# A change to a kernel

A Trainium2 kernel in Tile. Each change is traced through the code before it is run; then its result is given, and at the end why.

## The inputs

From the reference program:

~~~python
D_MODEL = 1024
BATCH = 1
SEQ = 256
DEPTH = 2
CHUNK = 64
Q_BLOCK = 128
HEAD_DIM = 64
ATTN_HEADS = D_MODEL // 128
CONV_GROUPS = D_MODEL // 256
HGRN_HEADS = D_MODEL // 256
CONV_WIDTH = 3
ATTN_W = ATTN_HEADS * HEAD_DIM
CONV_C = CONV_GROUPS * HEAD_DIM
HGRN_W = HGRN_HEADS * HEAD_DIM
D_MIX = ATTN_W + CONV_C + HGRN_W
IN_SIZES = (ATTN_W, ATTN_W, ATTN_W, ATTN_HEADS,
            CONV_C, CONV_C, CONV_C,
            HGRN_W, HGRN_W, HGRN_W, HGRN_W)
D_IN = sum(IN_SIZES)
IN_SPLITS = [int(v) for v in np.cumsum(IN_SIZES)[:-1]]
D_FF = (7 * D_MODEL) // 2
N_EXPERTS = 8
TOP_K = 2
N_DENSE = (DEPTH + 1) // 2
N_MOE = DEPTH // 2
EPS = 1e-6
FORGET_BIAS_MEAN = 3.0
MASK_VALUE = -1e30
MASK_LOG_DECAY = -1e4
TINY = 1e-30
GRID_W = 64
A_HEADS = 8
A_KV_HEADS = 2
A_GROUP = A_HEADS // A_KV_HEADS
A_HEAD_DIM = 64
AXIAL_THETA = 10000.0
B_HEADS = 8
B_QK_DIM = 32
B_V_DIM = 2 * B_QK_DIM
B_ROT_DIM = B_QK_DIM // 4
ROPE_THETA = 500000.0
C_HEADS = 8
C_Q_RANK = 384
def setup_inputs(seed=0):
    out = dict(first_inputs(seed))
    for name, value in second_inputs(seed + 1).items():
        if name != "x":
            out[name + "_2"] = value
    return out
def setup_inputs(seed=0):
    import zlib
    import numpy as np
    out = dict(_drawn_inputs(seed))
    spreads = {}
    factors = {'hgrn_lb_logits': 6.948,
     'moe_router_b': 4.407,
     'ln1_g_2': 6.103,
     'a_q_norm_2': 8.0,
     'a_k_norm_2': 8.0,
     'b_lambda_2': 5.302,
     'b_subln_2': 8.0,
     'c_q_norm_2': 8.0,
     'c_kv_norm_2': 8.0,
     'ln2_g_2': 3.248,
     'final_g_2': 2.739}
    for name, (base, spread) in spreads.items():
        noise = np.random.default_rng([zlib.crc32(name.encode()), seed]).standard_normal(out[name].shape)
        drawn = base * np.exp(spread * noise) if base else spread * noise
        out[name] = __import__('jax').numpy.asarray(drawn.astype(out[name].dtype))
    for name, factor in factors.items():
        out[name] = (out[name] * factor).astype(out[name].dtype)
    return out
~~~

## The kernel

This version passes the check below. Parts that the changes do not touch are left out, as marked.

~~~python
import math
from contextlib import ExitStack, contextmanager, nullcontext
import numpy as np
import concourse.bacc as bacc
import concourse.bass as bass
import concourse.tile as tile
from concourse import mybir
from concourse.bass_utils import run_bass_kernel_spmd
F32 = mybir.dt.float32
F32R = mybir.dt.float32r
BF16 = mybir.dt.bfloat16
I32 = mybir.dt.int32
# ... lines 13 to 17 left out
DEPTH, SEQ, D, NT = 2, 256, 1024, 2
D_FF, D_FF_2, NE, CAP = 3584, 4096, 8, 128
EPS, TINY = 1e-6, 1e-30
P = 128
# ... lines 22 to 32 left out
def pack(w, chunks, nk, k_outer=False):
    units = []
    cols = [np.concatenate([w[:, a:b] for a, b in c], axis=1) if len(c) > 1 else w[:, c[0][0]:c[0][1]]
            for c in chunks]
    ng = w.shape[0] // (nk * P)
    order = ([(c, g) for g in range(ng) for c in range(len(cols))] if k_outer
             else [(c, g) for c in range(len(cols)) for g in range(ng)])
    for c, g in order:
        u = cols[c][g * nk * P:(g + 1) * nk * P].reshape(nk, P, -1).transpose(1, 0, 2)
# ... lines 42 to 52 left out
def constants():
# ... lines 54 to 60 left out
        same = (u // (2 * m)) == (t // (2 * m))
# ... lines 62 to 70 left out
    tri8 = np.tril(np.ones((NE, NE)), -1).reshape(1, NE * NE).astype(f)
    neg = np.where(t <= u, 0.0, -1e30).astype(f)
    s = np.arange(SEQ)
# ... lines 74 to 79 left out
def layout(a):
# ... lines 81 to 91 left out
    cols.append(a["moe_router_w"][0].reshape(8, P, NE).transpose(1, 0, 2).reshape(P, 64))
    d["p_col"] = np.ascontiguousarray(np.concatenate(cols, axis=1))
    row = lambda *v: np.concatenate([x.reshape(-1) for x in v])[None, :]
    d["p_row"] = row(*[a["attn_f_bias"][l] for l in range(DEPTH)], a["moe_router_b"][0],
                     *[v for l in range(DEPTH) for v in (a["a_q_norm_2"][l], a["a_k_norm_2"][l], a["b_lambda_2"][l])],
                     d.pop("c_tri8"))
    d["p_lb"] = row(a["hgrn_lb_logits"])
# ... lines 99 to 101 left out
    for l in range(DEPTH):
# ... lines 103 to 105 left out
        d[f"w1o{l}"] = pack(a["w_out"][l], even(D, 512), 4, True)
# ... lines 107 to 111 left out
        d[f"w2br{l}"] = np.concatenate([pack(a["w_branch_2"][l, n], [c], 4) for c in even(D, 512) for n in range(3)])
        d[f"w2o{l}"] = pack(a["w_out_2"][l], even(D, 512), 4, True)
        d[f"w2f{l}"] = pack(a["w_ff1_2"][l], even(D_FF_2, 512), 4)
        d[f"w2d{l}"] = pack(a["w_ff2_2"][l], even(D, 512), 4, True)
    d["wfg"] = pack(a["ffn_w_gate"][0], even(D_FF, 512), 4)
    d["wfu"] = pack(a["ffn_w_up"][0], even(D_FF, 512), 4)
    d["wfd"] = pack(a["ffn_w_down"][0], even(D, 512), 4, True)
    for k, n in (("wmg", "moe_w_gate"), ("wmu", "moe_w_up"), ("wmd", "moe_w_down")):
        for e in range(NE):
            w = a[n][0, e]
            d[f"{k}{e}"] = pack(w, even(w.shape[1], 512), 4, k == "wmd")
# ... lines 123 to 129 stand in the diff
        self.ctx, self.tc, self.nc, self.A = ctx, tc, tc.nc, dram
        pool = lambda name, **k: ctx.enter_context(tc.tile_pool(name=name, bufs=1, **k))
        self.cp, self.xp = pool("const"), pool("xpool")
        self.wp, self.sm = pool("weights"), pool("small")
        self.plan, self.parts_of, self.on_pool, self.hold, self.skip = [], {}, False, False, 0
        self.spare, self.slow, self.pending, self.ready, self.side, self.rate, self.credit = [], None, [], {}, None, 0.0, 0.0
        self.ps, self.rows = pool("psum", space=PSUM), pool("rows")
        self.started, self.gain, self.following = None, None, ()
        self.setup()
    lb, oml, first = (), (), []
    def setup(self):
        nc, cp, A = self.nc, self.cp, self.A
        self.x = []
        for t in range(NT):
            x = self.xp.tile([P, D], F32, name=f"x{t}")
            nc.sync.dma_start(x, A["x"][t * P:(t + 1) * P, :])
            self.x.append(x)
        self.col = cp.tile([P, A["p_col"].shape[1]], F32, name="col")
# ... lines 148 to 153 left out
        n = A["p_row"].shape[1]
        self.prow = cp.tile([P, n], F32, name="row")
# ... lines 156 to 173 left out
        self.tri8 = self.prow[:, n - NE * NE:].rearrange("p (a b) -> p a b", a=NE)
    @contextmanager
    def phase(self, name, pieces=1, extra=0, probs=4, share=0.0):
        with self.tc.tile_pool(name=name, bufs=1, reuse_waits="tile") as pool, self.tc.manual_schedule(engines={PE}):
            self.pieces, self.extra, self.extra_pool, self.loads, self.probs = pieces, extra, pool, 0, probs
            self.pool_share, self.spare = share, []
            yield pool
    def unit(self, src, nk, n):
        raw = self.load(src, nk * n)
        return self.unit_parts(raw, nk, n, self.on_pool)
    def load(self, src, n):
        i = self.loads % (RAW + self.extra + len(self.spare))
        self.loads += 1
        if self.slow:
            raw = self.slow[0]
        elif i < RAW:
            raw = self.wp.tile([P, 1024], F32, name="raw", bufs=RAW)
        elif i < RAW + self.extra:
            raw = self.extra_pool.tile([P, 1024], F32, name="rawx", bufs=self.extra)
        else:
            raw = self.spare[i - RAW - self.extra]
        self.nc.sync.dma_start(raw[:, :n], src)
        return raw
# ... lines 197 to 203 stand in the diff
        cut = 0 if on_pool else int(size * (1 - self.pool_share)) // P * P
        for i, j in ((0, cut), (cut, size)) if self.pieces == 2 else ((0, size),):
            nc.scalar.activation(hi[:, i:j], raw[:, i:j], AF.Copy)
        for engine, i, j in ((nc.vector, 0, cut), (nc.gpsimd, cut, size)):
            if i < j:
                engine.tensor_sub(lo[:, i:j], raw[:, i:j], hi[:, i:j].bitcast(F32))
        return tuple(v[:, :nk * n].rearrange("p (k n) -> p k n", k=nk) for v in (hi, lo))
    def whalf(self, name, i, h, nk=4, n=512):
        if (name, i, h) in self.parts_of:
            return self.parts_of.pop((name, i, h))
        k = -(-nk // 2)
        a, b = ((0, k), (k, nk))[h]
        if (name, i, h) in self.ready:
            return self.unit_parts(self.ready.pop((name, i, h)), b - a, n, self.on_pool)
        return self.unit(self.A[name][i * P:(i + 1) * P, a * n:b * n], b - a, n)
    def follow(self, plan):
        self.plan, self.hold = list(plan)[::-1], False
        for i in range(PARTS - 1):
            self.advance()
    def advance(self, on_pool=False):
        if self.skip:
            self.skip -= 1
        elif self.plan:
            key = self.plan.pop()
            self.on_pool = on_pool
# ... lines 229 to 249 stand in the diff
        nc = self.nc
        if gain is None:
            nc.scalar.activation(dh, src, AF.Copy)
            nc.vector.tensor_sub(dl, src, dh.bitcast(F32))
        else:
            nc.scalar.activation(dh, src, AF.Copy, scale=gain)
            nc.vector.scalar_tensor_tensor(dl, src, gain, dh.bitcast(F32), op0=OP.mult, op1=OP.subtract)
    def transpose_split(self, src, X, k0, ts, gain=None):
        nc = self.nc
        n = len(src)
        p = self.psum("tp", 2).rearrange("p (k n) -> p k n", k=4)
        for i, s in enumerate(src):
            nc.tensor.transpose(p[:, i, :], s, self.ident)
        if gain is None:
            self.split(p[:, :n, :], X[0][:, k0:k0 + n, ts], X[1][:, k0:k0 + n, ts])
        else:
            for i in range(n):
                self.split(p[:, i, :], X[0][:, k0 + i, ts], X[1][:, k0 + i, ts], gain[:, i:i + 1])
# ... lines 268 to 274 left out
    def row(self, t, shape=(P, D), dt=F32):
        return self.rows.tile(list(shape), dt, name=f"row{t}", bufs=1)
    def gain_row(self, i):
        g = self.rows.tile([P, D], F32, name="gain", bufs=1)
        self.nc.scalar.dma_start(g, self.A["p_gain"][i:i + 1, :].broadcast_to([P, D]))
        return g
    def row_rms(self, src, dst, gain):
# ... lines 282 to 284 left out
        halves = [slice(i * D // 2, (i + 1) * D // 2) for i in range(2)]
        for i, c in enumerate(halves):
            nc.scalar.activation(dst[:, c], src[:, c], AF.Square, scale=D ** -0.5, accum_out=ss[:, i:i + 1])
        nc.vector.tensor_scalar(ms[:, 0:1], ss[:, 0:1], ss[:, 1:2], EPS, op0=OP.add, op1=OP.add)
        nc.gpsimd.tensor_tensor(ms[:, 1:2], ms[:, 0:1], self.nhalf[:, 0:1], op=OP.pow)
        for c in halves:
            nc.vector.scalar_tensor_tensor(dst[:, c], src[:, c], ms[:, 1:2], gain[:, c], op0=OP.mult, op1=OP.mult)
# ... lines 292 to 302 left out
    def xT(self, name="xT"):
        return tuple(self.xp.tile([P, 8, SEQ], F32R, name=name + s, bufs=1) for s in "hl")
    def norm_tile(self, t, X, gain):
        r = self.row_rms(self.x[t], self.row(t), gain)
# ... lines 307 to 311 left out
    def fetch_gain(self):
        if self.following:
            self.gain = self.gain_row(self.following[0])
    def start_norm(self):
        if self.following and self.following[1]:
            X = self.xT()
            r, out = self.norm_tile(0, X, self.gain)
            self.later(out, KN["n0"])
            self.started = X, r
    def norm_T(self, i, after=3):
        if self.started:
            (X, r0), self.started = self.started, None
        else:
            if self.gain is None:
                self.gain = self.gain_row(i)
            X = self.xT()
            r0, out = self.norm_tile(0, X, self.gain)
            out()
        r1, out = self.norm_tile(1, X, self.gain)
        self.later(out, after)
        self.gain = None
        return X, [r0, r1]
    def tok(self, t):
        return slice(t * P, (t + 1) * P)
    def gemm(self, X, name, i, nk=4, n=512, groups=2, bank=("mm", 2)):
        W = [self.wunit(name, i * groups + g, nk, n) for g in range(groups)]
        for t in range(NT):
            p = self.psum(*bank)[:, :n]
            for g in range(groups):
                self.mm(p, X, g * nk, self.tok(t), W[g], g == 0, g == groups - 1)
            yield t, p
    def later(self, fn, after=1):
        if after == 0:
            return fn()
        self.pending.append([after, fn])
    def tick(self, all_of_them=False):
        ahead = not all_of_them and not self.hold
        if ahead and not KN["pb"]:
            self.advance()
        due = []
        for p in self.pending:
            p[0] -= 1
            if p[0] <= 0 or all_of_them:
                due.append(p)
        self.pending = [p for p in self.pending if p not in due]
        for p in due:
            p[1]()
        if ahead and KN["pb"]:
            self.advance()
        if not all_of_them:
            self.credit += self.rate
            while self.side and self.credit >= 1:
                self.credit -= 1
                self.step()
    def step(self):
        if next(self.side, self) is self:
            self.side = None
    def alongside(self, steps, rate, delay=0):
        self.side, self.rate, self.credit = steps, rate, -rate * delay
    def drain(self):
        while self.side:
            self.step()
    def add_out(self, acc, t, n):
        c = slice(n * 512, (n + 1) * 512)
        self.nc.vector.tensor_add(self.x[t][:, c], acc, self.x[t][:, c])
    def out_gemm(self, Y, name, parts=((0, 1), (2, 3)), last=True, before=None):
        if last:
            self.fetch_gain()
        for qs in parts:
            W = [[self.whalf(name, q // 2 * 2 + n, q % 2) for q in qs] for n in range(2)]
            for t in range(NT):
                if before and parts[-1] == qs:
                    before(t)
                for n in range(2):
                    p = self.psum(*(("acc", 4) if last and t else ("mm", 2)))
                    for i, q in enumerate(qs):
                        self.mm(p, Y, 2 * q, self.tok(t), [W[n][i]], i == 0, i == len(qs) - 1)
                    self.add_out(p, t, n)
                if t == 0 and parts[-1] == qs and last:
                    self.start_norm()
    def ffn(self, X, pool, chunks, up_fn, down):
        acc = [[self.psum("acc", 4) for _ in range(2)] for _ in range(NT)]
        def do_down(c, H):
            W = [self.wunit(down, c * 2 + n) for n in range(2)]
            for t in range(NT):
                for n in range(2):
                    self.mm(acc[t][n], H, 0, self.tok(t), W[n], c == 0, c == chunks - 1)
                    if c == chunks - 1:
                        self.add_out(acc[t][n], t, n)
                if t == 0 and c == chunks - 1:
# ... lines 402 to 404 left out
        for c in range(chunks):
            H = tuple(pool.tile([P, 4, SEQ], F32R, name="hT" + s, bufs=2) for s in "hl")
            for t, h in up_fn(c):
                self.later(lambda t=t, h=h, H=H: self.transpose_split(
                    [h[:, i * P:(i + 1) * P] for i in range(4)], H, 0, self.tok(t)), KN["h"])
            if prev is not None:
                do_down(c - 1, prev)
            prev = H
        self.tick(True)
        do_down(chunks - 1, prev)
    def dense_ffn(self, l):
        nc = self.nc
        with self.phase(f"ffn{l}", extra=5, share=KN["pf"]) as pool:
            X, _ = self.norm_T(2 * l + 1)
# ... lines 419 to 429 left out
    def relu_ffn(self, l):
        nc = self.nc
        with self.phase(f"ff2{l}", extra=5, share=KN["pf"]) as pool:
            X, _ = self.norm_T(5 + 2 * l)
# ... lines 434 to 484 left out
    def mixer1(self, l):
        nc, ps, sm = self.nc, self.ps, self.sm
        with self.phase(f"mix{l}", pieces=2, probs=3, share=KN["pm"]) as pool:
            tl = lambda name, shape, dt=F32, bufs=1, tag=None: pool.tile(shape, dt, name=name, tag=tag or name, bufs=bufs)
            X, _ = self.norm_T(2 * l, KN["nm"])
            lfh, lfl, rk, rq, rv, dc, av, sz, sn, sf = ({} for _ in range(10))
            name = f"w1b{l}"
            szg = self.rows.tile([P, NT, 512], F32, name="gain", bufs=1)
# ... lines 493 to 530 left out
            def decay_sums():
# ... lines 532 to 536 left out
                d = sm.tile([P, NT, 8], F32, name="dc")
                nc.vector.tensor_copy(d, p)
                for t in range(NT):
                    dc[t] = d[:, t, :]
            self.later(decay_sums, KN["dc"])
# ... lines 542 to 547 left out
            Y = self.xT("yT")
            kT, qT = tl("kT", [66, 8, SEQ]), tl("qT", [66, 8, SEQ])
            def finish(y, k0, scale=None):
                g = y.rearrange("p t g d -> p (t g) d")
                self.group_rms(g, 8, pool, g)
                if scale is not None:
# ... lines 554 to 556 left out
                for t in range(NT):
                    self.later(lambda t=t: self.transpose_split(
                        [self.flat(y[:, t], 2 * i, 2 * i + 2) for i in range(2)], Y, k0, self.tok(t),
                        self.g_out[l][:, k0:k0 + 2]), KN["fin"] + t)
# ... lines 561 to 563 left out
            for which, dst, gain in ((1, kT, self.g_k[l]), (2, qT, self.gq[l])):
                for t, p in self.gemm(X, name, which):
                    n = tl("qkn", [P, 8, 66], bufs=3, tag="tok")
                    self.group_rms(p.rearrange("p (h d) -> p h d", h=8), 8, pool, n[:, :, 0:64])
                    if which == 1:
                        nc.vector.memset(n[:, :, 64:65], 1.0)
                        nc.vector.tensor_scalar(n[:, :, 65:66], dc[t].unsqueeze(2), -1.0, None, op0=OP.mult)
                    else:
                        nc.vector.tensor_copy(n[:, :, 64:65], dc[t].unsqueeze(2))
                        nc.vector.memset(n[:, :, 65:66], 1.0)
                    self.later(lambda n=n, t=t, dst=dst, gain=gain: self.heads_T(
                        dst, [n[:, h, :] for h in range(8)], t, gain[:66], 66), KN["qk"])
                if which == 1:
                    self.alongside(hgrn(), KN["rH"], KN["dH"])
# ... lines 578 to 580 left out
            self.drain()
            self.alongside(self.fox(l, pool, qT, kT, av, Y), KN["rF"], KN["dF"])
# ... lines 583 to 601 left out
            self.drain()
            self.tick(True)
# ... lines 604 to 624 left out
    def softmax_rows(self, L, nh, S, pool, sums, name="prob", scale=1.0):
        nc, sm = self.nc, self.sm
        L = L[:, :nh * S].rearrange("p (h s) -> p h s", h=nh)
        nm = sm.tile([P, 4], F32, name="nm", bufs=3)[:, :nh]
        nc.vector.tensor_reduce(nm, L, axis=AX.X, op=OP.max, negate=True)
        if scale != 1.0:
            nc.vector.tensor_scalar(nm, nm, scale, None, op0=OP.mult)
        pr = pool.tile([P, 512], F32, name=name, bufs=self.probs)[:, :nh * S].rearrange("p (h s) -> p h s", h=nh)
        for i in range(nh):
            nc.scalar.activation(pr[:, i, :], L[:, i, :], AF.Exp, bias=nm[:, i:i + 1], scale=scale,
                                 accum_out=sums[:, i:i + 1])
        return pr
    def probs_T(self, blocks, pool, k):
# ... lines 638 to 640 left out
        for i, b in enumerate(blocks):
# ... lines 642 to 648 left out
    def fox(self, l, pool, qT, kT, av, Y):
# ... lines 650 to 652 left out
        for k in range(len(steps) + 2):
            if k > 1:
# ... lines 655 to 662 left out
                if h0 + 4 // (t + 1) == 8:
                    ya = self.over_sums(o[t], sums[t], pool)
                    self.group_rms(ya, 8, pool, ya)
                    self.later(lambda ya=ya, t=t: self.transpose_split(
                        [self.flat(ya, 2 * i, 2 * i + 2) for i in range(4)], Y, 0, self.tok(t), self.g_out[l][:, 0:4]),
                        KN["ya"])
# ... lines 669 to 688 left out
    def hgrn(self, l, pool, lfh, lfl, rk, rq, rv, y_r):
        nc = self.nc
        qk, R, At, Ax = {}, {}, {}, {}
        for c in range(2):
            cs = slice(c * P, (c + 1) * P)
# ... lines 694 to 697 left out
            qk[c] = pool.tile([P, 4, P], F32, name="qkT", bufs=2)
            nc.scalar.activation(qk[c], tp, AF.Copy)
            for t in range(NT):
                E = R[c, t] = pool.tile([P, 8, P], F32, name="tree", bufs=2) if c else self.row(t, (P, 8, P))
                for half in range(2):
                    dp = self.psum("acc", 4)
                    m = self.seg[:, t + 4 * half:t + 4 * half + 4, :]
                    nc.tensor.matmul(dp, lfh[t][:, cs], m, start=True, stop=False)
                    nc.tensor.matmul(dp, lfl[t][:, cs], m, start=False, stop=True)
                    nc.scalar.activation(E[:, 4 * half:4 * half + 4, :], dp.rearrange("p (k n) -> p k n", k=4),
                                         AF.Exp)
                x = 0 if t == 0 else 7
                nc.vector.tensor_mul(E[:, x, :], E[:, x, :], qk[c][:, 2 if t == 0 else 1, :])
                for j in range(7):
                    for up in range(2):
                        v = lambda a: a.rearrange("p (b u m) -> p b u m", u=2, m=1 << j)[:, :, up, :]
                        e = v(E[:, j + 1 - t, :])
                        nc.vector.tensor_mul(e, e, v(qk[c][:, t if up else 2 + t, :]))
                yield
        for c in range(2):
            At[c] = pool.tile([P, 4, P], F32, name="At", bufs=2)
            Ax[c] = pool.tile([P, 2, P], F32, name="Ax", bufs=2)
            for jj in range(-1, 7, 2):
                for h in range(2):
                    hs = slice(64 * h, 64 * h + 64)
                    lp = self.psum("acc", 4).rearrange("p (j t n) -> p j t n", j=2, t=2)
                    for j in (jj, jj + 1):
                        for t in range(NT):
                            a, b = ((qk[c][hs, 2 + t, :], qk[c][hs, t, :]) if j < 0
# ... lines 727 to 737 left out
            for h in range(2):
                hs = slice(64 * h, 64 * h + 64)
                xp = self.psum("tp", 2)[:, :P]
                nc.tensor.matmul(xp, R[c, 0][hs, 0, :], R[c, 1][hs, 7, :], start=True, stop=True)
                nc.scalar.activation(Ax[c][:, h, :], xp, AF.Copy)
            yield
        o = [self.psum("acc", 4)[:, :256].rearrange("p (h d) -> p h d", h=4) for _ in range(NT)]
        for i in range(4):
            c, h = divmod(i, 2)
            v = slice(i * 64, (i + 1) * 64)
# ... lines 748 to 753 left out
    def moe(self, l):
        nc, sm, A = self.nc, self.sm, self.A
        with self.phase("moe", extra=8, share=KN["pe"]) as pool:
            spare = self.ahead.tile([P, 4, D], F32, name="spare", tag="qT", bufs=1)
            self.spare = [spare[:, i, :] for i in range(4)]
# ... lines 759 to 761 left out
            X, h = self.norm_T(2 * l + 1, KN["n1"])
            H, gate, pos = {}, {}, {}
            most, most_i = (pool.tile([P, 1], t, name=n) for n, t in (("most", F32), ("mosti", I32)))
            lg, gates = (pool.tile([P, NT, NE], F32, name=n) for n in ("lg", "gates"))
            mask = pool.tile([P, NT, NE], BF16, name="mask")
            small = lambda name, shape: pool.tile(shape, F32, name=name, bufs=2)
            def route():
                w = pool.tile([P, 8, 2, NE], F32R, name="wrouter")
                self.split(self.w_router, w[:, :, 0, :], w[:, :, 1, :])
                for t in range(NT):
                    p = self.psum("tp", 2)
                    for k in range(8):
                        a, b = (v[:, k, self.tok(t)] for v in X)
                        nc.tensor.matmul(p[:, :2 * NE], a, w[:, k].rearrange("p a e -> p (a e)"), start=k == 0, stop=False)
                        nc.tensor.matmul(p[:, :NE], b, w[:, k, 0, :], start=False, stop=k == 7)
                    nc.vector.tensor_add(lg[:, t], p[:, :NE], self.prow[:, 16:24])
                    nc.vector.tensor_add(lg[:, t], lg[:, t], p[:, NE:2 * NE])
                    others = lg[:, t].unsqueeze(2).to_broadcast([P, NE, NE])
                    own = lg[:, t].unsqueeze(1).to_broadcast([P, NE, NE])
                    gt, eq = small("gt", [P, NE, NE]), small("eq", [P, NE, NE])
# ... lines 782 to 785 left out
                    rank = small("rank", [P, NE])
# ... lines 787 to 789 left out
                    if t == 1:
                        nm = small("rnm", [P, NT])
                        nc.vector.tensor_reduce(nm, lg, axis=AX.X, op=OP.max, negate=True)
                        for i in range(NT):
                            nc.scalar.activation(gates[:, i], lg[:, i], AF.Exp, bias=nm[:, i:i + 1])
                        self.advance(KN["u1"])
                    H[t] = tuple(pool.tile([P, D], F32R, name=f"h{t}{s}") for s in "hl")
# ... lines 797 to 801 left out
                for t in range(NT):
                    p = self.psum("tp", 2)[:, :NE]
# ... lines 804 to 806 left out
                    pos[t] = pool.tile([P, NE], F32, name=f"pos{t}")
# ... lines 808 to 810 left out
                self.advance(KN["u2"])
            def weigh():
                s = small("rsm", [P, NT])
                nc.vector.tensor_mul(gates, gates, mask)
                nc.vector.tensor_reduce(s, gates, axis=AX.X, op=OP.add)
                nc.vector.reciprocal(s, s)
                nc.vector.tensor_tensor(gates, gates, s.unsqueeze(2).to_broadcast([P, NT, NE]), op=OP.mult)
                for t in range(NT):
                    gate[t] = gates[:, t]
                p = self.psum("tp", 2)[:, :NE]
# ... lines 821 to 832 stand in the diff
                self.overflow(pool, H, gate, pos)
            self.fetch_gain()
            with self.tc.manual_schedule(engines=OTHERS):
                self.skip = KN["sk"]
                self.experts(pool, H, gate, pos, range(2, NE))
    def overflow(self, pool, H, gate, pos):
        nc = self.nc
        later = [pool.tile([P, NE], F32, name=f"later{t}") for t in range(NT)]
        for t in range(NT):
# ... lines 842 to 850 stand in the diff
    def fetch_ahead(self, n):
        for key in self.plan[::-1][:n]:
            name, i, h = key
            self.ready[key] = self.load(self.A[name][i * P:(i + 1) * P, h * 1024:(h + 1) * 1024], 1024)
    def expert_plan(self):
        chunks = D_FF // 512
        chunk = lambda e, k, u: [(f"wm{k}{e}", 2 * u + i, h) for i in range(2) for h in range(2)]
        return [x for e in range(NE) for c in range(chunks + 1)
                for x in ((chunk(e, "g", c) + chunk(e, "u", c) if c < chunks else [])
                          + (chunk(e, "d", c - 1) if c else []))] + self.first
    def first_weights(self):
        self.plan, self.hold = self.expert_plan()[::-1], True
        self.advance()
        for i in range(PARTS - 2):
            self.later(self.advance, KN["fw"] + i)
    def experts(self, pool, H, gate, pos, span, dense=None, route=None, weigh=None):
        nc = self.nc
# ... lines 868 to 874 stand in the diff
                    nc.vector.tensor_scalar(oh[t][:, i * P:(i + 1) * P], self.iota, pos[t][:, e + i:e + i + 1],
                                            None, op0=OP.is_equal)
            yield
            for f in range(0, 8, 2):
                p = self.psum(*(("acc", 4) if dense and e == 0 and f % 4 else ("tp", 2))).rearrange(
                    "p (k n) -> p k n", k=2)
                for k in range(2):
                    for t in range(NT):
                        for s in range(2):
                            nc.tensor.matmul(p[:, k, :], H[t][s][:, (f + k) * P:(f + k + 1) * P], oh[t],
                                             start=t == 0 and s == 0, stop=t == 1 and s == 1)
                self.split(p, x[0][:, f:f + 2, :], x[1][:, f:f + 2, :])
                yield
            for i in range(2):
                o = ohT[e + i] = pool.tile([P, NT, P], F32R, name="ohT", bufs=3)
                p = self.psum("tp", 2)
                for t in range(NT):
                    nc.tensor.transpose(p[:, t * P:(t + 1) * P], oh[t][:, i * P:(i + 1) * P].bitcast(F32), self.ident)
                nc.vector.tensor_copy(o, p[:, :SEQ].rearrange("p (t n) -> p t n", t=2))
                g = gs[e + i] = pool.tile([P, 1], F32, name="gs", bufs=3)
                p = self.psum("tp", 2)[:, :NE]
                for t in range(NT):
                    nc.tensor.matmul(p, oh[t][:, i * P:(i + 1) * P].bitcast(F32), gate[t], start=t == 0, stop=t == 1)
                nc.vector.tensor_copy(g, p[:, e + i:e + i + 1])
                yield
        def scatter(e, ye, t, n, i=None):
            p = self.psum("mm", 2)
            for s in range(2):
                nc.tensor.matmul(p, ohT[e][:, t, :], ye[s][:, n if i is None else i, :], start=s == 0, stop=s == 1)
            self.add_out(p, t, n)
        def dense_gate():
            hs = []
            def keep(t, p):
                if t == 0:
                    weigh()
                    hs.extend(self.row(s, (P, NT, 512), F32R) for s in range(2))
                self.split(p, hs[0][:, t, :], hs[1][:, t, :])
            for t, p in self.gemm(dense, "wmg0", 0):
                if t == 0:
                    self.later(lambda p=p: keep(0, p), 4)
            keep(1, p)
            for i in range(3):
                self.step()
# ... lines 918 to 923 stand in the diff
                    nc.tensor.matmul(p, one_hot[0][t][:, :P], hs[s][:, t, :], start=t == 0 and s == 0,
                                     stop=t == 1 and s == 1)
            return p
        def routed():
            yield from route()
            yield from gather(0)
        if dense:
            self.alongside(routed(), 1)
        else:
            self.alongside(gather(span[0]), 1)
            for _ in range(KN["g0"]):
                self.step()
        for e in span:
            if self.slow and e and e % 2 == 0:
                self.alongside(gather(e), 1)
                self.drain()
            ts = self.tok(e % 2)
            acc = [self.psum("acc", 4) for _ in range(2)]
            def down(c, Hc, n):
# ... lines 943 to 950 stand in the diff
                    pg = self.psum("mm", 2)
                    for g in range(2):
                        self.mm(pg, X[e], 4 * g, ts, self.wunit(f"wmg{e}", 2 * c + g), g == 0, g == 1)
                sg = pool.tile([P, 512], F32, name="esilu", bufs=2)
                nc.scalar.activation(sg, pg, AF.Silu)
                pu = self.psum("mm", 2)
                for g in range(2):
                    self.mm(pu, X[e], 4 * g, ts, self.wunit(f"wmu{e}", 2 * c + g), g == 0, g == 1)
                h = pool.tile([P, 512], F32, name="ehid", bufs=2)
                Hc = tuple(pool.tile([P, 4, P], F32R, name="ehT" + s, bufs=2) for s in "hl")
# ... lines 961 to 985 stand in the diff
                continue
            for n in range(2):
                down(chunks - 1, prev, n)
            ye = tuple(self.row(s, (P, NT, 512), F32R) for s in range(2))
            for n in range(2):
                self.split(acc[n], ye[0][:, n, :], ye[1][:, n, :], gs[e])
            for t in range(NT):
                for n in range(2):
                    self.later(lambda e=e, ye=ye, t=t, n=n: scatter(e, ye, t, n), KN["sc"] + 2 * t + n)
        self.tick(True)
# ... lines 996 to 1046 left out
    def heads_T(self, dst, blocks, t, scale=None, rows=P):
        nc = self.nc
        for g in range(0, len(blocks), 4):
            b = blocks[g:g + 4]
            tp = self.psum("tp", 2).rearrange("p (k n) -> p k n", k=4)
            for i, s in enumerate(b):
                nc.tensor.transpose(tp[:rows, i, :], s, self.ident)
            o = lambda a: a[:rows, g:g + len(b), self.tok(t)]
            if isinstance(dst, tuple):
                self.split(tp[:rows, :len(b), :], o(dst[0]), o(dst[1]), scale)
            else:
                nc.scalar.activation(o(dst), tp[:rows, :len(b), :], AF.Copy, scale=1.0 if scale is None else scale)
    def parts(self, n, stationary, pool):
        nc = self.nc
        s = pool.tile([P, 8, 3, 32], F32R, name="parts", tag="gate", bufs=3)
        hi, lo = (s[:, :, 0:2, :], s[:, :, 2, :]) if stationary else (s[:, :, 0:3:2, :], s[:, :, 1, :])
        scale = 32 ** -0.5 if stationary else 1.0
        nc.scalar.activation(hi, n.unsqueeze(2).to_broadcast([P, 8, 2, 32]), AF.Copy, scale=scale)
        nc.vector.scalar_tensor_tensor(lo, n, scale, s[:, :, 0, :].bitcast(F32), op0=OP.mult, op1=OP.subtract)
        return s
    def parts_T(self, dst, s, g0, t):
        nc = self.nc
        for g in (0, 4):
# ... lines 1070 to 1072 left out
            if g:
                nc.scalar.activation(dst[:, g0 + g:g0 + g + 4, self.tok(t)], tp[:96], AF.Copy)
            else:
                nc.vector.tensor_copy(dst[:, g0 + g:g0 + g + 4, self.tok(t)], tp[:96])
    def flat(self, a, lo, hi):
        return a[:, lo:hi, :].rearrange("p a b -> p (a b)")
    def mixer2(self, l):
        nc, sm = self.nc, self.sm
        with self.phase(f"att{l}", pieces=2, share=KN["pa"]) as pool:
            tl = lambda name, shape, dt=F32, bufs=1, tag=None: (
                self.ahead if (tag or name) == "qT" else pool).tile(shape, dt, name=name, tag=tag or name, bufs=bufs)
            with self.tc.manual_schedule(engines=OTHERS) if self.parts_of else nullcontext():
                X, _ = self.norm_T(4 + 2 * l, KN["na"])
                tab, nlam, gsub = self.params2(l, pool)
            wa, wb = f"w2a{l}", f"w2b{l}"
            Y = self.xT("yT")
            low = tuple(tl("low" + s, [P, 5, SEQ], F32R) for s in "hl")
            cqT, ckvT = tuple(v[:, 0:3, :] for v in low), tuple(v[:, 3:5, :] for v in low)
            kaT = tuple(tl("kaT" + s, [P, 1, SEQ], F32R) for s in "hl")
            qaT = tl("qaT", [P, 2, 4, SEQ], F32R, tag="wide0")
            qaT = (qaT[:, 0], qaT[:, 1])
            kr, va = {}, {}
            for t, p in self.gemm(X, wb, 0, bank=("acc", 4)):
                n = self.low_rms(p[:, 0:256], 256, pool)
                self.later(lambda n=n, t=t: self.transpose_split(
                    [n[:, i * P:(i + 1) * P] for i in range(2)], ckvT, 0, self.tok(t), self.g_ckv[l]), KN["low"])
# ... lines 1099 to 1101 left out
                self.later(lambda n=n, t=t: self.transpose_split([self.flat(n, 0, 2)], kaT, 0, self.tok(t)), KN["axk"])
            for t, p in self.gemm(X, wb, 1, bank=("acc", 4)):
                n = self.axial(p, 8, tab[:, t, 0:2, :], pool)
                self.later(lambda n=n, t=t: self.transpose_split(
                    [self.flat(n, 2 * j, 2 * j + 2) for j in range(4)], qaT, 0, self.tok(t)), KN["axq"])
            for t, p in self.gemm(X, wa, 0, n=416, bank=("acc", 4)):
                n = self.low_rms(p[:, 0:384], 384, pool)
                self.later(lambda n=n, t=t: self.transpose_split(
                    [n[:, i * P:(i + 1) * P] for i in range(3)], cqT, 0, self.tok(t), self.g_cq[l]), KN["low"])
                kr[t] = tl(f"kr{t}", [P, 1, 32])
                self.rotate(kr[t], p[:, 384:416].unsqueeze(1), self.rope_c[:, t, :], 1, 16, pool)
            qbT, kbT = (tl(n, [96, 16, SEQ], F32R, tag=g) for n, g in (("qbT", "qT"), ("kbT", "kT")))
            def values():
                v = self.rows.tile([P, NT, 8, 64], F32, name="gain", bufs=1)
                return [v[:, t] for t in range(NT)]
            vb = values()
            for which, dst in ((2, qbT), (3, kbT)):
                for t, p in self.gemm(X, wb, which):
                    n = tl("qb", [P, 16, 32], tag="tok", bufs=3)
# ... lines 1121 to 1123 left out
                    for g in (0, 8):
                        s = self.parts(n[:, g:g + 8], which == 2, pool)
                        self.later(lambda s=s, t=t, dst=dst, g=g: self.parts_T(dst, s, g, t), KN["qb"] + g // 8)
                if which == 2:
                    pick = lambda a, kv, j: tuple(v[64 * kv:64 * kv + 64, j, :] for v in a)
                    self.alongside(self.attend(pool, [
                        [(pick(qaT, kv, j + i), pick(kaT, kv, 0), va, kv, 4 * kv + j + i) for i in range(2)]
                        for kv in range(2) for j in (0, 2)], Y, 0), KN["rA"])
            for t, p in self.gemm(X, wb, 4):
                nc.scalar.activation(vb[t], p.rearrange("p (h d) -> p h d", h=8), AF.Copy)
            merged = tl("merged", [P, NT, D], tag="wide0")
            def merge(n, c, src, k0):
                cs = slice(c * 512, (c + 1) * 512)
# ... lines 1137 to 1141 left out
                W = self.wunit(f"w2br{l}", c * 3 + n)
                for t in range(NT):
                    p = self.psum("mm", 2)
                    self.mm(p, src, k0, self.tok(t), W, True, True)
# ... lines 1146 to 1149 left out
            self.drain()
            self.alongside(self.attend_diff(nlam, gsub, pool, qbT, kbT, vb, Y, 4), KN["rB"], KN["dB"])
            for c in range(2):
                merge(0, c, Y, 0)
            self.drain()
            qT, kT = (tl(n, [96, 2, 8, SEQ], F32R) for n in ("qT", "kT"))
            qT, kT = (tuple(a[:, i] for i in range(2)) for a in (qT, kT))
            v = values()
            qc = [tl("qc", [P, 8, 96], tag="tok", bufs=3) for t in range(NT)]
            for c in range(2):
                for t, p in self.gemm(cqT, f"w2q{l}", c, nk=3, n=384, groups=1):
                    p = p.rearrange("p (h d) -> p h d", h=4)
                    h = slice(4 * c, 4 * c + 4)
                    nc.scalar.activation(qc[t][:, h, 0:64], p[:, :, 0:64], AF.Copy)
                    self.rotate(qc[t][:, h, 64:96], p[:, :, 64:96], self.rope_c[:, t, :], 4, 16, pool)
                    if c == 1:
                        self.later(lambda t=t: self.heads_T(
                            qT, [qc[t][:, h, :] for h in range(8)], t, 96 ** -0.5, 96), KN["qc"])
            W = self.wunit(f"w2kv{l}", 0, 2, 1024)
            for t in range(NT):
                kc = tl("kc", [P, 8, 96], tag="tok", bufs=3)
                for c in range(2):
                    p = self.psum("mm", 2)
                    self.mm(p, ckvT, 0, self.tok(t), W, True, True, 512 * c, 512)
                    p = p.rearrange("p (h d) -> p h d", h=4)
                    h = slice(4 * c, 4 * c + 4)
                    nc.scalar.activation(kc[:, h, 0:64], p[:, :, 0:64], AF.Copy)
                    nc.vector.tensor_copy(v[t][:, h, :], p[:, :, 64:128])
                nc.vector.tensor_copy(kc[:, :, 64:96], kr[t].to_broadcast([P, 8, 32]))
                self.later(lambda kc=kc, t=t: self.heads_T(kT, [kc[:, h, :] for h in range(8)], t, None, 96), KN["kc"])
            yc = tuple(tl("ycT" + s, [P, 5, SEQ], F32R, tag="low" + s) for s in "hl")
            self.alongside(self.attend(pool, [
                [tuple(tuple(a[:, h + i, :] for a in b) for b in (qT, kT)) + (v, h + i, h + i) for i in range(2)]
                for h in range(0, 8, 2)], yc, 0), KN["rC"], KN["dC"])
            for c in range(2):
                merge(1, c, Y, 4)
            self.drain()
            M = self.xT("yT")
# ... lines 1188 to 1192 left out
            for c in range(2):
                merge(2, c, yc, 0)
                for t in range(NT):
                    self.later(lambda t=t, c=c: merged_T(t, c), KN["mT"] + t)
# ... lines 1197 to 1204 left out
    def logits(self, q, k, t):
        L = self.psum("acc", 4)
        for i in range(2):
            o = L[:, i * SEQ:(i + 1) * SEQ]
            pairs = ([(q[i][0], k[i][0]), (q[i][0], k[i][1]), (q[i][1], k[i][0])] if isinstance(q[i], tuple)
                     else [(q[i], k[i])])
            for n, (a, b) in enumerate(pairs):
                self.nc.tensor.matmul(o, a[:, self.tok(t)], b, start=n == 0, stop=n == len(pairs) - 1)
        return L
    def attend(self, pool, pairs, Y, k0):
# ... lines 1215 to 1217 left out
        for k in range(NT * n + 2):
            if k > 1:
# ... lines 1220 to 1223 left out
                for i, (_, _, v, hv, h) in enumerate(pairs[j]):
                    for s in range(NT):
                        nc.tensor.matmul(o[t][:, h, :], pT[:, 2 * i + s, :], v[s][:, hv, :], start=s == 0, stop=s == 1)
                if j == n - 1:
                    y = self.over_sums(o[t], sums[t], pool)
                    self.later(lambda y=y, t=t: self.transpose_split(
                        [self.flat(y, 2 * i, 2 * i + 2) for i in range(4)], Y, k0, self.tok(t)), KN["y2"])
# ... lines 1231 to 1233 left out
            if k < NT * n:
# ... lines 1235 to 1240 left out
                probs[k] = self.softmax_rows(L, 2, SEQ, pool, sums[t][:, h0:h0 + 2])
# ... lines 1242 to 1249 left out
    def attend_diff(self, nlam, gsub, pool, qT, kT, v, Y, k0):
        nc, sm = self.nc, self.sm
        probs, o, sums = {}, {}, {}
        for k in range(NT * 8 + 4):
            if k > 4 and k % 2:
# ... lines 1255 to 1261 left out
                if h0 == 6:
                    y = self.over_sums(o[t], sums[t][:, :, 0], pool)
                    self.group_rms(y, 8, pool, y)
                    self.later(lambda y=y, t=t: self.diff_T(y, Y, k0, t, gsub), KN["yd"])
# ... lines 1266 to 1268 left out
            if k < NT * 8:
# ... lines 1270 to 1275 left out
                pr = self.softmax_rows(L, 2, SEQ, pool, sums[t][:, h, :])
# ... lines 1277 to 1282 left out
    def diff_T(self, y, Y, k0, t, gain):
# ... lines 1284 to 1286 left out
        self.split(tp, Y[0][:, k0:k0 + 4, self.tok(t)], Y[1][:, k0:k0 + 4, self.tok(t)], gain)
    def final(self, out):
        g = self.gain or self.gain_row(8)
        for t in range(NT):
            self.nc.sync.dma_start(out[t * P:(t + 1) * P, :], self.row_rms(self.x[t], self.row(t), g))
STAGES = [("mix", 0), ("ffn", 0), ("mix", 1), ("moe", 1), ("att", 0), ("ff2", 0), ("att", 1), ("ff2", 1), ("fin", 0)]
def emit(tc, dram, out, stages=STAGES):
    with ExitStack() as ctx:
# ... lines 1295 to 1297 left out
        gains = {"mix": 0, "ffn": 1, "moe": 1, "att": 4, "ff2": 5, "fin": 8}
        then = {a: (gains[b[0]] + 2 * b[1], b[0] != "fin", b[0]) for a, b in zip(stages, stages[1:])}
        if ("att", 0) in stages:
            e.first = [("w2b0", i, h) for i in range(2) for h in range(2)]
# ... lines 1302 to 1311 left out
        with ExitStack() as scope:
            e.ahead = scope.enter_context(tc.tile_pool(name="ahead", bufs=1, reuse_waits="tile"))
# ... lines 1314 to 1324 left out
        if stages[-1][0] == "fin":
# ... lines 1326 to 1329 left out
def kernel(**inputs):
# ... lines 1331 to 1333 left out
    dram = {k: nc.dram_tensor(f"in_{k}_dram", v.shape, mybir.dt.from_np(v.dtype), kind="ExternalInput").ap()
# ... lines 1335 to 1341 left out
~~~

## The check

Each version is built for the chip and then run in the instruction-level simulator with its race detector on. The run must end, and the outputs must be finite and agree with the reference within bounds. A version can fail by a data race, a semaphore race, a deadlock, NaN or inf, wrong values, a read of memory that it has not written, or a refusal by the build. The simulator fills memory that was never written with NaN and refuses most reads of bytes that still belong to an earlier tile. Tile gives a tile its slot at its first write; tiles of one tag take their slots in the order in which the code first writes them, while other ready work may be reordered; a deadlock over slots is found when the kernel is built.

## Change 1, to the kernel above

~~~diff
--- before.py
+++ after.py
@@ -123,7 +123,7 @@
     d["x"] = np.ascontiguousarray(a["x"][0])
     return d
 RAW, PARTS = 4, 5
-KN = {"na": 3, "nm": 3, "sk": 1, "pb": 1, "fa": 4, "g0": 3, "n0": 3, "n1": 3, "gr": 0.3, "fw": 1, "u1": 0, "u2": 1, "u34": (1, 0),"em": 1, "eh": 3, "sc": 1, "h": 2, "pm": 0.5, "pa": 0.5, "pe": 0.25, "pf": 0, "dc": 5, "fin": 4, "qk": 5, "ya": 4, "rH": 1.6, "dH": 1, "rF": 0.75, "dF": 2, "low": 5, "axk": 7, "axq": 7, "qb": 5, "qc": 4, "kc": 3, "dB": 3, "dC": 3, "mT": 2, "y2": 3, "yd": 5, "rA": 0.63, "rB": 0.95, "rC": 0.48}
+KN = {"gn": 1, "na": 3, "nm": 3, "sk": 1, "pb": 1, "fa": 10, "g0": 3, "n0": 3, "n1": 3, "gr": 0.3, "fw": 1, "u1": 0, "u2": 1, "u34": (1, 0),"em": 1, "eh": 3, "sc": 1, "h": 2, "pm": 0.5, "pa": 0.5, "pe": 0.25, "pf": 0, "dc": 5, "fin": 4, "qk": 5, "ya": 4, "rH": 1.6, "dH": 1, "rF": 0.75, "dF": 2, "low": 5, "axk": 7, "axq": 7, "qb": 5, "qc": 4, "kc": 3, "dB": 3, "dC": 3, "mT": 2, "y2": 3, "yd": 5, "rA": 0.63, "rB": 0.95, "rC": 0.48}
 OTHERS = {mybir.EngineType.DVE, mybir.EngineType.Activation, mybir.EngineType.Pool}
 class Emitter:
     def __init__(self, ctx, tc, dram):
@@ -197,7 +197,7 @@
     def unit_parts(self, raw, nk, n, on_pool=False):
         nc, wp = self.nc, self.wp
         if self.slow:
-            hi, lo = (v[:, self.loads % 2, :] for v in self.slow[1:])
+            hi, lo = self.slow[1:]
         else:
             hi, lo = (wp.tile([P, 1024], F32R, name=g, bufs=PARTS) for g in ("whi", "wlo"))
         size = nk * n
@@ -229,21 +229,23 @@
             self.parts_of[key] = self.whalf(*key)
             self.on_pool = False
     def wunit(self, name, i, nk=4, n=512):
-        return [self.whalf(name, i, h, nk, n) for h in range(2)]
+        half = lambda h: self.whalf(name, i, h, nk, n)
+        return [lambda h=h: half(h) for h in range(2)] if self.slow else [half(h) for h in range(2)]
     def mm(self, out, X, k0, ts, W, first, last, c0=0, n=None):
         nc = self.nc
         xh, xl = X
-        W = [(wh, wl, k) for wh, wl in W for k in range(wh.shape[1])]
-        for i, (wh, wl, k) in enumerate(W):
-            w = slice(c0, c0 + (wh.shape[2] if n is None else n))
-            f, l = first and i == 0, last and i == len(W) - 1
-            a, b = xh[:, k0 + i, ts], xl[:, k0 + i, ts]
-            h, o = wh[:, k, w], wl[:, k, w]
-            nc.tensor.matmul(out, a, h, start=f, stop=False)
-            nc.tensor.matmul(out, a, o, start=False, stop=False)
-            nc.tensor.matmul(out, b, h, start=False, stop=l)
-            if k == wh.shape[1] - 1:
-                self.tick()
+        for j, w in enumerate(W):
+            wh, wl = w() if callable(w) else w
+            for k in range(wh.shape[1]):
+                c = slice(c0, c0 + (wh.shape[2] if n is None else n))
+                f, l = first and j + k == 0, last and j == len(W) - 1 and k == wh.shape[1] - 1
+                a, b = xh[:, k0, ts], xl[:, k0, ts]
+                h, o = wh[:, k, c], wl[:, k, c]
+                nc.tensor.matmul(out, a, h, start=f, stop=False)
+                nc.tensor.matmul(out, a, o, start=False, stop=False)
+                nc.tensor.matmul(out, b, h, start=False, stop=l)
+                k0 += 1
+            self.tick()
     def psum(self, name, bufs):
         return self.ps.tile([P, 512], F32, name=name, bufs=bufs)
     def split(self, src, dh, dl, gain=None):
@@ -821,12 +823,12 @@
                 for t in range(NT):
                     nc.tensor.matmul(p, onesb, mask[:, t], start=t == 0, stop=t == 1)
                 nc.vector.tensor_reduce(most, p, axis=AX.X, op=OP.max)
+                nc.vector.tensor_copy(most_i, most)
             with self.tc.manual_schedule(engines=OTHERS):
                 if not self.plan:
                     self.follow(self.expert_plan())
                     self.hold = True
                 self.experts(pool, H, gate, pos, range(2), X, route, weigh)
-                nc.vector.tensor_copy(most_i, most)
                 self.fetch_ahead(KN["fa"])
             n = nc.values_load(most_i[0:1, 0:1], min_val=0, max_val=SEQ)
             with self.tc.If(n > CAP):
@@ -842,9 +844,7 @@
             nc.vector.tensor_scalar(later[t], pos[t], float(-CAP), None, op0=OP.add)
         kept = self.plan, self.parts_of, self.ready, self.loads
         self.plan, self.parts_of, self.ready = [], {}, {}
-        parts = self.xT("xT")
-        self.slow = (self.rows.tile([P, D], F32, name="gain", bufs=1),
-                     *(v.rearrange("p k n -> p (k n)").rearrange("p (a n) -> p a n", a=2) for v in parts))
+        self.slow = self.rows.tile([P, D], F32, name="gain", bufs=1), self.row(0, dt=F32R), self.row(1, dt=F32R)
         self.experts(pool, H, gate, later, range(NE))
         self.slow = None
         self.plan, self.parts_of, self.ready, self.loads = kept
@@ -868,7 +868,7 @@
         chunks = D_FF // 512
         X, ohT, gs, one_hot = {}, {}, {}, {}
         def gather(e):
-            x = X[e] = X[e + 1] = self.xT("xT" if e % 4 and not self.slow else "yT")
+            x = X[e] = X[e + 1] = self.xT("yT")
             oh = one_hot[e] = [pool.tile([P, SEQ], F32R, name=f"oh{t}", bufs=2) for t in range(NT)]
             for t in range(NT):
                 for i in range(2):
@@ -918,6 +918,9 @@
                 if i < 2:
                     self.advance(KN["u34"][i])
             self.hold, self.rate = False, KN["gr"]
+            for s in "hl":
+                x = self.xp.tile([P, 2, D], F32, name="xT" + s, bufs=1)
+                self.spare += [x[:, i, :] for i in range(2)]
             p = self.psum("mm", 2)
             for t in range(NT):
                 for s in range(2):
@@ -943,8 +946,6 @@
                 self.mm(acc[n], Hc, 0, slice(0, P), self.wunit(f"wmd{e}", c * 2 + n), c == 0, c == chunks - 1)
             prev = None
             for c in range(chunks):
-                if c == 2 and e % 2 and e != span[-1] and not self.slow:
-                    self.alongside(gather(e + 1), 0.3)
                 if dense and e == 0 and c == 0:
                     pg = dense_gate()
                 else:
@@ -961,25 +962,29 @@
                 self.later(lambda h=h, pu=pu, sg=sg: nc.vector.tensor_mul(h, pu, sg), KN["em"])
                 self.later(lambda h=h, Hc=Hc: self.transpose_split(
                     [h[:, k * P:(k + 1) * P] for k in range(4)], Hc, 0, slice(0, P)), KN["eh"])
+                if c == chunks - 1 and e % 2 and e != span[-1] and not self.slow:
+                    self.alongside(gather(e + 1), KN["gn"])
                 if prev is not None:
                     for n in range(2):
                         down(c - 1, prev, n)
                 prev = Hc
-            self.drain()
+            if self.slow or e == span[-1]:
+                self.drain()
             self.tick(True)
-            if e == NE - 1:
-                self.later(lambda: setattr(self, "skip", 1), 4)
+            if self.slow or e == NE - 1:
+                if not self.slow:
+                    self.later(lambda: setattr(self, "skip", 1), 4)
                 for n in range(2):
                     down(chunks - 1, prev, n)
-                    if n == 1:
+                    if n == 1 and not self.slow:
                         self.advance(True)
                     ye = tuple(pool.tile([P, 1, 512], F32R, name="yl" + s, tag=s, bufs=2) for s in ("esilu", "ehid"))
                     self.split(acc[n], ye[0][:, 0, :], ye[1][:, 0, :], gs[e])
                     for t in range(NT):
-                        if n == 0:
+                        if n == 0 and not self.slow:
                             self.later(lambda ye=ye, t=t: scatter(e, ye, t, 0, 0))
                         else:
-                            scatter(e, ye, t, 1, 0)
+                            scatter(e, ye, t, n, 0)
                             if t == 0 and not self.slow:
                                 self.start_norm()
                                 self.advance(True)
~~~

### Trace

1. Hunks in order.
 - KN: `"gn": 1` is new, `"fa"` goes from 4 to 10.
 - `unit_parts`: slow hi/lo become whole tiles instead of alternating halves.
 - `wunit`/`mm`: under `self.slow` the halves become callables; `k0` is stepped in place.
 - `most_i` copy moves into `weigh`.
 - `overflow`: `self.slow` uses tags `gain`, `row0`, `row1` instead of `gain` plus `xT`.
 - `gather`: X always in tag `yT`.
 - `dense_gate`: two [P,2,D] tiles under tags `xTh`/`xTl` are added to `self.spare`.
 - `experts`: gather(e+1) starts at c == chunks-1 at rate `gn`; drain only when slow or last; slow experts take the `esilu`/`ehid` ending.

2. `mm` arithmetic. For nk=4 the halves have 2 and 2 planes: k0 runs k0..k0+3, as `k0 + i` did. `first and j + k == 0` holds only on the first matmul; stop holds at the last j and last k. For nk=3 the halves are 2 and 1, for the kv unit 1 and 1; both count right. `out_gemm` passes `[W[n][i]]`, one tuple, and `callable` of a tuple is false. Ticks remain one per half. Accumulation flags are unchanged.

3. Slow halves. Does one hi/lo pair get overwritten before its matmuls? `wh, wl = w() if callable(w) else w` loads and splits half 0, issues six matmuls, ticks, and only then calls half 1. The next ACT/DVE/Pool writes are traced after those matmuls read the tile, so the tracked WAR orders them. With eager evaluation half 1 would have replaced half 0; the lambda closes that. `self.plan` is empty in overflow, so no tick enters `unit_parts` in between. Shapes: row tiles are [P,1024] F32R and size is 2*512=1024.

4. Who else takes `row0`/`row1` while slow holds them? The ordinary ye is `self.row(s, (P, NT, 512), F32R)`, but `if self.slow or e == NE - 1` sends every slow expert to the `pool.tile` form before `continue`. Expert 1's ye rows are read by scatters in `later`, flushed by `self.tick(True)` at the end of `experts`, before overflow. After overflow, expert 2's rows come after the last slow read. `gain`: `fetch_gain` runs after overflow. No row tile is needed after its successor's first write.

5. Slow ending. The four ticks of the two `down(c - 1, prev, n)` calls at c=6 run the multiply and transpose of the last chunk before `self.tick(True)`, so `prev` is full. Per n: down, split to ye (one tile per tag), `scatter(e, ye, t, n, 0)` at once. The second n takes the other of two slots; the next expert's `sg` reuses the first after its scatter. Index `i=0` suits the [P,1,512] shape. `start_norm`, `advance` and skip are guarded by `not self.slow`. Slow `gather(e)` at e=2: ohT[2] takes the third slot, ohT[3] the slot of ohT[0], whose scatter was traced already.

6. Is gather(e+1) complete before expert e+1 reads X? It is started at e=3, c=6, after pg and pu of c=6 were traced; those are the last reads of the old `yT`. Credit starts at 0 and each tick adds 1, so one step per tick. Ticks: down(5) n=0,1 with two halves each gives 4; down(6) gives 4 more; `tick(True)` gives none. That is 8. The steps: one for oh, four for f=0,2,4,6, two for i=0,1, and the eighth ends the generator. All x planes are in after tick 5, gs[4] and gs[5] after tick 7. Then e=4 reads X[4] with everything written. A count that closes with nothing over.

7. Rings in that tail. ohT bufs=3: ohT[3], ohT[4] are live; ohT[5] takes ohT[2]'s slot, whose scatters were issued in e=3's early ticks. gs[5] takes gs[2]'s slot, read at the end of e=2. gs[3] is still live when `self.split(acc[n], ..., gs[e])` reads it. For e=5, ohT[6] takes ohT[3]'s slot (scattered in e=4), ohT[7] takes ohT[4]'s (scattered in e=5's early ticks). No slot waits on a later read.

8. The removed drain. At e=0 the side is routed(). `pu` for c=0 reads X[0] under the same printed step counts as before, and `one_hot[0]` is read in `dense_gate`, so route has finished there. What gather has left after that runs at 0.3 per tick; six more chunks give over 40 ticks before the tail, 12 or more steps for at most seven. It ends within expert 0. For e=2: three forced steps write planes 0-3, then f=4 and f=6 run in the two ticks of g=0 before g=1 reads planes 4-7. Even experts thus leave no side running.

9. Spare `xT`. Is the normed X still needed when the new tile is first written? X is read by route's matmuls and `self.gemm(dense, "wmg0", 0)`. Both are traced before `x = self.xp.tile([P, 2, D], F32, name="xT" + s, bufs=1)`; gather now uses `yT`, and overflow no longer calls `self.xT("xT")`. Size is 2*1024*4 = 8192 bytes, the same as 8*256*4. The list of spares becomes 8, the modulus 16 becomes 20.

10. Can a load hit the spare after `start_norm` takes `xT` for the next stage? Per expert: 7 chunks times 12 units = 84; eight make 672, plus 4 `first` units = 676. Overflow restores `loads`. With n from 0 to 675, indices 16..19 fall last at n=656..659; 660..675 map to 0..15. `start_norm` runs in expert 7 after the last down, units 668..671, were consumed. The last spare `xT` units were therefore split to hi/lo earlier. If up to five units were loaded before this phase (lines left out), n=659 is at most unit 664, still before 668. This closes, by count.

11. `fetch_ahead(10)`: ten consecutive loads hit ten distinct buffers among 20, and `self.ready.pop` takes them in plan order before any further load. Each is 1024 columns, the expert half. A modulus switch in mid-round only alters which raw is refilled; its earlier split was already traced.

12. `most_i`: the copy follows the reduce into `most` on VectorE, under tracked dependency; `weigh` is called by `keep(0, p)` on the dense path, before `values_load`. Both tiles are [P,1] in SBUF.

13. Weighing. No fault was followed to an end. The riskiest new access is the DMA into spare `xT` near the end of expert 7, closed by `i = self.loads % (RAW + self.extra + len(self.spare))` with 676 units; next is X[e+1] after the removed drain, closed by eight ticks for eight steps. Left-out lines (route's yields, the start of the plan) bear on the counts of steps 8 and 10. The forecast is a pass.

Verdict before the run: it passes the check (chance of passing: 82 in 100).

### Result

The version passed the check.

## Why change 1 passed

A near version deadlocked:

~~~text
DeadlockException: Deadlock detected!
Tile xTh_5273 (needed by I-5493, InstDMACopy from kernel.py::195) is waiting for a slot of tag 'xTh' (without tag= or offset=, a tile's tag is its name) of pool 'xpool' (bufs=1); all of that tag's slots are held by xTh_5272.
Tile xTl_5275 (needed by I-5524, InstDMACopy from kernel.py::195) is waiting for a slot of tag 'xTl' (without tag= or offset=, a tile's tag is its name) of pool 'xpool' (bufs=1); all of that tag's slots are held by xTl_5274.
[cut]
~~~

From that version to this one:

~~~diff
--- before.py
+++ after.py
@@ -124,5 +124,5 @@
     return d
 RAW, PARTS = 4, 5
-KN = {"gn": 1, "na": 3, "nm": 3, "sk": 1, "pb": 1, "fa": 4, "g0": 3, "n0": 3, "n1": 3, "gr": 0.3, "fw": 1, "u1": 0, "u2": 1, "u34": (1, 0),"em": 1, "eh": 3, "sc": 1, "h": 2, "pm": 0.5, "pa": 0.5, "pe": 0.25, "pf": 0, "dc": 5, "fin": 4, "qk": 5, "ya": 4, "rH": 1.6, "dH": 1, "rF": 0.75, "dF": 2, "low": 5, "axk": 7, "axq": 7, "qb": 5, "qc": 4, "kc": 3, "dB": 3, "dC": 3, "mT": 2, "y2": 3, "yd": 5, "rA": 0.63, "rB": 0.95, "rC": 0.48}
+KN = {"gn": 1, "na": 3, "nm": 3, "sk": 1, "pb": 1, "fa": 10, "g0": 3, "n0": 3, "n1": 3, "gr": 0.3, "fw": 1, "u1": 0, "u2": 1, "u34": (1, 0),"em": 1, "eh": 3, "sc": 1, "h": 2, "pm": 0.5, "pa": 0.5, "pe": 0.25, "pf": 0, "dc": 5, "fin": 4, "qk": 5, "ya": 4, "rH": 1.6, "dH": 1, "rF": 0.75, "dF": 2, "low": 5, "axk": 7, "axq": 7, "qb": 5, "qc": 4, "kc": 3, "dB": 3, "dC": 3, "mT": 2, "y2": 3, "yd": 5, "rA": 0.63, "rB": 0.95, "rC": 0.48}
 OTHERS = {mybir.EngineType.DVE, mybir.EngineType.Activation, mybir.EngineType.Pool}
 class Emitter:
@@ -919,6 +919,7 @@
                     self.advance(KN["u34"][i])
             self.hold, self.rate = False, KN["gr"]
-            self.spare += [self.xp.tile([P, 8, SEQ], F32, name="xT" + s, bufs=1).rearrange(
-                "p (a k) n -> p a (k n)", a=2)[:, a] for s in "hl" for a in range(2)]
+            for s in "hl":
+                x = self.xp.tile([P, 2, D], F32, name="xT" + s, bufs=1)
+                self.spare += [x[:, i, :] for i in range(2)]
             p = self.psum("mm", 2)
             for t in range(NT):
~~~

The easiest place to break is the borrowed `xT` space. The rule comes from the code and the message: `xpool` gives tag `xTh` one slot (`bufs=1`), and a tile keeps its slot until its last access.

In the near version, the comprehension `for s in "hl" for a in range(2)` calls `self.xp.tile` four times, so each tag gets two tiles. They become the last four `spare` entries, and `load` rotates over all entries. The first `xTh` tile is therefore loaded again a round after the second is first written. `xTh_5273` waits for the slot of `xTh_5272`, which cannot be released before those later loads. The message names this pair, and `xTl_5275` against `xTl_5274`, at `InstDMACopy` instructions, which fits the DMA in `load`.

Here `x = self.xp.tile([P, 2, D], F32, name="xT" + s, bufs=1)` runs once per `s`. `self.spare += [x[:, i, :] for i in range(2)]` gives two views of one tile, so no second tile competes for the slot during the rotation. `gather` always using `yT`, and `overflow` using row tiles, keep other `xT` requests away until `start_norm`. Nothing in the message points at `fa`.

The trace in hindsight. Steps 9 and 10 decided it: the old X is finished before the spare tile's first write, and the last spare `xT` load, n=659, comes before `start_norm` takes `xT`. The recount agrees: 12 × 7 = 84, 8 × 84 + 4 = 676, modulus 4 + 8 + 8 = 20, eight ticks for eight gather steps.

What no step says is why two `spare` entries per tag can coexist in one slot; step 1 only lists the two tiles. Steps 8, 10 and 13 lean on left-out lines for route's yields and for units loaded before the phase. The result settles the doubts about the removed drain and the `oh`, `ohT` and `gs` rings for the simulator; a chip is not run.

To carry over. When buffers are borrowed from a `bufs=1` tag and used in rotation, count how many times `tile()` is called per tag: where the order of use is fixed, as under `manual_schedule` here, two such tiles can deadlock, and making the entries views of one tile avoids it. Then check that the last rotated use comes before the tag's next tile.
